# A change to a kernel

A Trainium2 kernel in Tile. Each change is traced through the code before it is run; then its result is given, and at the end why.

## The inputs

From the reference program:

~~~python
D_MODEL = 1024
BATCH = 1
SEQ = 256
DEPTH = 2
HEAD_DIM = 64
N_ATTN_HEADS = 8
N_KV_GROUPS = 2
GQA_RATIO = N_ATTN_HEADS // N_KV_GROUPS
ATTN_WIDTH = N_ATTN_HEADS * HEAD_DIM
N_MLP_GROUPS = 8
MLP_WIDTH = N_MLP_GROUPS * HEAD_DIM
MIX_WIDTH = ATTN_WIDTH + MLP_WIDTH
KV_WIDTH = N_KV_GROUPS * HEAD_DIM
N_BRANCH = 3
GATE_WIDTH = N_ATTN_HEADS * N_BRANCH
IN_SIZES = [ATTN_WIDTH] + [KV_WIDTH] * 6 + [GATE_WIDTH, MLP_WIDTH, MLP_WIDTH]
IN_WIDTH = ATTN_WIDTH + 6 * KV_WIDTH + GATE_WIDTH + 2 * MLP_WIDTH
ROT_DIM = HEAD_DIM // 4
ROPE_THETA = 500000.0
CMP_LEN = 32
CMP_STRIDE = 16
CMP_HIDDEN = 256
SEL_LEN = 64
N_SELECT = 16
WINDOW = 512
Q_BLOCK = 128
CHUNK = 128
D_FF = 2816
CONV_WIDTH = 3
PLE_DIM = 256
NORM_EPS = 1e-6
NEG = -1e30
FORCED = 1e9
kernel_name = "hybrid_nsa_gmlp_convffn_trunk"
_drawn_inputs = setup_inputs
def setup_inputs(seed: int = 0) -> dict:
    key = jax.random.key(seed)
    ks = jax.random.split(key, 32)
    L = DEPTH
    def nrm(k, shape, scale):
        return jax.random.normal(k, shape, dtype=jnp.float32) * scale
    def gain(k, shape):
        return 1.0 + nrm(k, shape, 0.05)
    return {
        "x": nrm(ks[0], (BATCH, SEQ, D_MODEL), 1.0),
        "p": nrm(ks[1], (DEPTH, BATCH, SEQ, PLE_DIM), 1.0),
        "pre_mix_g": gain(ks[2], (L, D_MODEL)),
        "w_in": nrm(ks[3], (L, D_MODEL, IN_WIDTH), D_MODEL ** -0.5),
        "cmp_pe": nrm(ks[4], (L, 2, CMP_LEN, HEAD_DIM), 0.1),
        "cmp_w1": nrm(ks[5], (L, 2, CMP_LEN * HEAD_DIM, CMP_HIDDEN), (CMP_LEN * HEAD_DIM) ** -0.5),
        "cmp_b1": nrm(ks[6], (L, 2, CMP_HIDDEN), 0.02),
        "cmp_w2": nrm(ks[7], (L, 2, CMP_HIDDEN, HEAD_DIM), CMP_HIDDEN ** -0.5),
        "cmp_b2": nrm(ks[8], (L, 2, HEAD_DIM), 0.02),
        "gmlp_ln_g": gain(ks[9], (L, MLP_WIDTH)),
        "gmlp_ln_b": nrm(ks[10], (L, MLP_WIDTH), 0.02),
        "gmlp_ws": nrm(ks[11], (L, N_MLP_GROUPS, CHUNK, CHUNK), 0.5 * CHUNK ** -0.5),
        "gmlp_bs": 1.0 + nrm(ks[12], (L, N_MLP_GROUPS, CHUNK), 0.1),
        "attn_out_g": gain(ks[13], (L, ATTN_WIDTH)),
        "mlp_out_g": gain(ks[14], (L, MLP_WIDTH)),
        "w_o": nrm(ks[15], (L, MIX_WIDTH, D_MODEL), MIX_WIDTH ** -0.5),
        "post_mix_g": gain(ks[16], (L, D_MODEL)),
        "pre_ffn_g": gain(ks[17], (L, D_MODEL)),
        "w_up": nrm(ks[18], (L, D_MODEL, 2 * D_FF), D_MODEL ** -0.5),
        "conv_w": nrm(ks[19], (L, CONV_WIDTH, 2 * D_FF), CONV_WIDTH ** -0.5),
        "conv_b": nrm(ks[20], (L, 2 * D_FF), 0.02),
        "w_down": nrm(ks[21], (L, D_FF, D_MODEL), D_FF ** -0.5),
        "post_ffn_g": gain(ks[22], (L, D_MODEL)),
        "ple_norm_g": gain(ks[23], (L, D_MODEL)),
        "w_ple_gate": nrm(ks[24], (L, D_MODEL, D_MODEL), D_MODEL ** -0.5),
        "w_ple_proj": nrm(ks[25], (L, PLE_DIM, D_MODEL), PLE_DIM ** -0.5),
    }
def setup_inputs(seed=0):
    import zlib
    import numpy as np
    out = dict(_drawn_inputs(seed))
    spreads = {}
    factors = {'cmp_b1': 3.416, 'gmlp_ln_g': 5.071, 'gmlp_ln_b': 23.874, 'ple_norm_g': 7.337}
    for name, (base, spread) in spreads.items():
        noise = np.random.default_rng([zlib.crc32(name.encode()), seed]).standard_normal(out[name].shape)
        drawn = base * np.exp(spread * noise) if base else spread * noise
        out[name] = __import__('jax').numpy.asarray(drawn.astype(out[name].dtype))
    for name, factor in factors.items():
        out[name] = (out[name] * factor).astype(out[name].dtype)
    return out
~~~

## The kernel

This version passes the check below.

~~~python
from contextlib import ExitStack
import numpy as np
import concourse.bass as bass
import concourse.tile as tile
from concourse import mybir
from concourse._compat import with_exitstack
F32 = mybir.dt.float32
F32R = mybir.dt.float32r
BF = mybir.dt.bfloat16
AF = mybir.ActivationFunctionType
ALU = mybir.AluOpType
P = 128
L = 2
S = 256
D = 1024
NF = 22
EPS = 1e-6
NEG = -1e30
QCOLS = [h * 64 + d for j in range(4) for h in (j, j + 4) for d in range(64)]
HEADS = [h for j in range(4) for h in (j, j + 4)]
GCOLS = [h * 3 + b for b in range(3) for h in HEADS]
C_KV = list(range(512, 768)) + list(range(768, 896)) + list(range(1024, 1152))
C_Q = QCOLS
C_V = list(range(896, 1024)) + list(range(1152, 1280)) + [1280 + c for c in GCOLS]
C_U = list(range(1304, 1816))
C_G = list(range(1816, 2328))
PAR = {}
_o = 0
for _n, _w in (("bs", 8), ("pe", 32), ("b1", 4), ("conv_w", 132), ("conv_b", 44), ("w2", 256), ("b2", 128)):
    PAR[_n] = (_o, _w)
    _o += _w
NPAR = _o
ROW = {}
_o = 0
for _n, _w in (("pre_mix", 1024), ("ln_g", 512), ("ln_b", 512), ("mlp_out", 512), ("attn_out", 512),
               ("post_mix", 1024), ("pre_ffn", 1024), ("post_ffn", 1024), ("ple", 1024)):
    ROW[_n] = (_o, _w)
    _o += _w
NROW = _o
CST = {}
_o = 0
for _n, _w in (("cos", 32), ("sin", 32), ("ccos", 16), ("csin", 16), ("mask", 256), ("cmask", 32),
               ("cones", 32), ("blk", 8), ("fold", 128), ("ident", 128)):
    CST[_n] = (_o, _w)
    _o += _w
NCST = _o
CHUNKS = []
CHUNKS += [(k, 2048) for k in (("KV", 0), ("KV", 1), ("Q", 0), ("Q", 1), ("G", 0), ("G", 1), ("w1", 0, 0), ("w1", 0, 1),
                               ("U", 0), ("U", 1), ("w1", 1, 0), ("w1", 1, 1))]
CHUNKS += [(("V", 0), 1120), (("V", 1), 1120)]
CHUNKS += [(("wo", i), 2048) for i in (2, 3, 0, 1)]
CHUNKS += [(("proj",), 2048)]
LAG = 7
TAIL = 3
FFN = []
_d = 0
for _f in range(NF):
    FFN.append(("up", _f))
    if _f >= LAG and (_f - LAG) % 2 == 1 and _d < 11 - TAIL:
        FFN.append(("down", _d))
        _d += 1
FFN += [("down", i) for i in range(_d, 11)]
CHUNKS += [(k, 2048) for k in FFN]
CHUNKS += [(("gate", n, i), 2048) for n in range(2) for i in range(2)]
NCH = len(CHUNKS)
CIDX = {c[0]: i for i, c in enumerate(CHUNKS)}
COFF = []
_o = 0
for _l in range(L):
    for _k, _w in CHUNKS:
        COFF.append(_o)
        _o += P * _w
WTOT = _o
HL_BUFS = 5
RAW_BUFS = 3
M_BUFS = 16
G_BUFS = 6
QX = (7, 7)
NUP = 0
XA = 3
TK = (0, 0, 0)
FINE = False
AX = (5, 1)
EL, TL, VL = 1, 2, 3
EV = 4
FL = [1.0] * 20
@with_exitstack
def tile_trunk(ctx: ExitStack, tc: tile.TileContext, x, pT, wst, par, rows, wsT, cst, out):
    nc = tc.nc
    E = ctx.enter_context
    keep = E(tc.tile_pool(name="keep", bufs=1))
    rawp = E(tc.tile_pool(name="rawp", bufs=RAW_BUFS))
    hlp = E(tc.tile_pool(name="hlp", bufs=HL_BUFS))
    parp = E(tc.tile_pool(name="parp", bufs=2))
    mp = E(tc.tile_pool(name="mp", bufs=M_BUFS))
    gp = E(tc.tile_pool(name="gp", bufs=G_BUFS))
    x0p = E(tc.tile_pool(name="x0p", bufs=1))
    kp = E(tc.tile_pool(name="kp", bufs=1))
    x1p = E(tc.tile_pool(name="x1p", bufs=1))
    sm = E(tc.tile_pool(name="sm", bufs=16))
    psp = E(tc.tile_pool(name="psp", bufs=8, space=bass.MemoryType.PSUM))
    E(tc.manual_schedule())
    cnt = [0]
    def nm(s):
        cnt[0] += 1
        return f"{s}_{cnt[0]}"
    def m(cols=512, dt=F32):
        return mp.tile([P, cols], dt, tag="m", name=nm("m"))
    def grow():
        return gp.tile([P, 512], F32, tag="g", name=nm("g"))
    def ps():
        return psp.tile([P, 512], F32, tag="ps", name=nm("ps"))
    def small(c=1):
        return sm.tile([P, c], F32, tag=f"s{c}", name=nm("s"), bufs={1: 16, 2: 16, 6: 2, 8: 6}.get(c, 4 if c < 48 else 2))
    raws, hls = {}, {}
    st = {"dma": 0, "split": 0, "col": 0, "fine": False, "old": 0, "tick": 0}
    finished = set()
    pend = []
    NT = L * NCH
    def emit_dma(parts=1):
        i = st["dma"]
        if i >= NT:
            return
        w = CHUNKS[i % NCH][1]
        r = rawp.tile([P, 2048], F32, tag="raw", name=nm("raw"))
        src = wst[COFF[i]:COFF[i] + P * w].rearrange("(p c) -> p c", p=P)
        for j in range(parts):
            a, b = j * w // parts, (j + 1) * w // parts
            nc.sync.dma_start(r[:, a:b], src[:, a:b])
        raws[i] = r
        st["dma"] += 1
    def split_high():
        i = st["split"]
        w = CHUNKS[i % NCH][1]
        a = st["col"]
        if a == 0:
            hls[i] = hlp.tile([P, 2, 2048], F32R, tag="hl", name=nm("hl"))
        b = a + (512 if st["fine"] else 1024)
        if b + 256 > w:
            b = w
        nc.scalar.activation(hls[i][:, 0, a:b], raws[i][:, a:b], AF.Copy)
        pend.append((i, a, b, b == w))
        st["col"] = b
        if b == w:
            st["col"] = 0
            st["split"] += 1
    def split_low():
        i, a, b, last = pend.pop(0)
        r, t = raws[i], hls[i]
        nc.vector.tensor_tensor(t[:, 1, a:b], r[:, a:b], t[:, 0, a:b].bitcast(F32), op=ALU.subtract)
        if last:
            raws.pop(i)
            emit_dma()
    def can_split():
        return st["split"] < NT and st["split"] - st["old"] < HL_BUFS
    def tick():
        st["tick"] += 1
        if st["fine"] or st["tick"] % 2 == 0:
            if pend:
                split_low()
            if can_split():
                split_high()
    def wget(l, key):
        i = l * NCH + CIDX[key]
        while st["split"] <= i:
            assert can_split(), (key, st)
            split_high()
        while pend and pend[0][0] <= i:
            split_low()
        return hls[i]
    def wdone(l, *keys):
        for key in keys:
            finished.add(l * NCH + CIDX[key])
        while st["old"] in finished:
            hls.pop(st["old"])
            st["old"] += 1
    h = keep.tile([P, 2, D], F32, name="h")
    cs = keep.tile([P, NCST], F32, name="cs")
    nc.sync.dma_start(h[:, 0], x[0:P, :])
    nc.sync.dma_start(cs, cst)
    def load_par(l):
        pt = parp.tile([P, NPAR], F32, tag="par", name=nm("par"))
        nc.sync.dma_start(pt, par[l])
        return pt
    def load_row(l, name):
        o, w = ROW[name]
        g = [grow() for _ in range(w // 512)]
        for i, v in enumerate(g):
            nc.sync.dma_start(v, rows[l, o + i * 512:o + (i + 1) * 512].partition_broadcast(P))
        return g
    g_in = load_row(0, "pre_mix")
    emit_dma(4)
    nc.sync.dma_start(h[:, 1], x[P:2 * P, :])
    for _ in range(RAW_BUFS - 1):
        emit_dma()
    pt = load_par(0)
    def C(n):
        o, w = CST[n]
        return cs[:, o:o + w]
    ident = C("ident")
    nhalf = keep.tile([P, 1], F32, name="nhalf")
    nc.vector.memset(nhalf, -0.5)
    junk = keep.tile([P, 512], BF, name="junk")
    sc = keep.tile([P, 2, 128], F32, name="sc")
    def new_x0():
        return x0p.tile([P, 2, 8, S], F32R, tag="x0", name=nm("X0"))
    X0 = new_x0()
    def load_ws(l):
        ws = [grow(), grow()]
        for i in range(2):
            nc.sync.dma_start(ws[i], wsT[l, :, i * 512:(i + 1) * 512])
            v = ws[i].rearrange("p (g t) -> p g t", g=4)
            nc.gpsimd.affine_select(v, v, pattern=[[0, 4], [1, P]], compare_op=ALU.is_ge, fill=0.0,
                                    base=0, channel_multiplier=-1)
        return ws
    def square_mean(src, acc):
        nc.scalar.activation(junk, src, AF.Square, scale=1.0 / 32, accum_out=acc)
    def rstd_of(ss, n):
        v = small()
        if n == 2:
            nc.vector.tensor_scalar(v, ss[:, 0:1], ss[:, 1:2], EPS, op0=ALU.add, op1=ALU.add)
        else:
            nc.vector.tensor_scalar(v, ss[:, 0:1], 2.0, EPS, op0=ALU.mult, op1=ALU.add)
        r = small()
        nc.gpsimd.tensor_tensor(r, v, nhalf, op=ALU.pow)
        return r
    def xpose(src, X, k0, t):
        b = ps()
        for c in range(4):
            nc.tensor.transpose(b[:, c * P:(c + 1) * P], src[:, c * P:(c + 1) * P], ident)
        bv = b.rearrange("p (k t) -> p k t", k=4)
        hi = X[:, 0, k0:k0 + 4, t * P:(t + 1) * P]
        nc.scalar.activation(hi, bv, AF.Copy)
        nc.vector.tensor_tensor(X[:, 1, k0:k0 + 4, t * P:(t + 1) * P], bv, hi.bitcast(F32), op=ALU.subtract)
    def mm3(o, X, k, t, w, start, stop):
        xh = X[:, 0, k, t * P:(t + 1) * P]
        xl = X[:, 1, k, t * P:(t + 1) * P]
        nc.tensor.matmul(o, xh, w[0], start=start, stop=False)
        nc.tensor.matmul(o, xh, w[1], start=False, stop=False)
        nc.tensor.matmul(o, xl, w[0], start=False, stop=stop)
    def norm_stat(t):
        ss = small(2)
        for n in range(2):
            square_mean(h[:, t, n * 512:(n + 1) * 512], ss[:, n:n + 1])
        return rstd_of(ss, 2)
    def gained(t, g):
        y = [m(), m()]
        for n in range(2):
            nc.vector.tensor_tensor(y[n], h[:, t, n * 512:(n + 1) * 512], g[n], op=ALU.mult)
        return y
    def xpose2(y, X, t):
        for n in range(2):
            xpose(y[n], X, 4 * n, t)
    def post_update(t, banks, gb):
        ss = small(2)
        tmp = [m(), m()]
        for n in range(2):
            square_mean(banks[n], ss[:, n:n + 1])
            nc.vector.tensor_tensor(tmp[n], banks[n], gb[n], op=ALU.mult)
        r = rstd_of(ss, 2)
        for n in range(2):
            hv = h[:, t, n * 512:(n + 1) * 512]
            nc.vector.scalar_tensor_tensor(hv, tmp[n], r, hv, op0=ALU.mult, op1=ALU.add)
    def rope(v, n, cos, sin, p=P):
        ab = m()[:p, :n * 32].rearrange("p (s n d) -> p s n d", s=2, n=n)
        a, b = ab[:, 0], ab[:, 1]
        nc.vector.tensor_tensor(a, v[:, :, 0:16], cos.unsqueeze(1).to_broadcast([p, n, 16]), op=ALU.mult)
        nc.vector.tensor_tensor(b[:, :, 0:8], v[:, :, 8:16], sin[:, 0:8].unsqueeze(1).to_broadcast([p, n, 8]),
                                op=ALU.mult)
        nc.vector.tensor_tensor(b[:, :, 8:16], v[:, :, 0:8], sin[:, 8:16].unsqueeze(1).to_broadcast([p, n, 8]),
                                op=ALU.mult)
        nc.vector.tensor_tensor(v[:, :, 0:16], a, b, op=ALU.add)
    def trans(o, ap):
        k = ap.shape[0]
        nc.tensor.transpose(o, ap, ident[:k, :k])
    def G(n):
        o, w = PAR[n]
        return pt[:, o:o + w]
    xpose2(gained(0, g_in), X0, 0)
    rs = [norm_stat(0), None]
    y_in = gained(1, g_in)
    rs[1] = norm_stat(1)
    for l in range(L):
        early = x1p.tile([P, 4, 1024], F32, tag="x1", name=nm("early"))
        kT = kp.tile([P, 2, 2, 528], F32R, tag="kt", name=nm("kT"))
        F = early[:, 0].rearrange("p (c t) -> p c t", c=4)
        def win(key, t, done, w=512, hooks={}):
            box = []
            def unit(k):
                if k == 0:
                    box.append(ps())
                W = wget(l, (key, k // 4))
                c0 = (k % 4) * w
                mm3(box[0][:, :w], X0, k, t, (W[:, 0, c0:c0 + w], W[:, 1, c0:c0 + w]), k == 0, k == 7)
                if k % 4 == 3 and t == 1:
                    wdone(l, (key, k // 4))
                if k == 7:
                    done(box.pop())
                if k in hooks:
                    hooks[k]()
            return [(w / 800.0, lambda k=k: unit(k)) for k in range(8)]
        todo = []
        due = [0.0, 0.0]
        def run(units, ticks=True):
            for c, u in units:
                u()
                due[1] += c if ticks else 0.0
                while due[1] >= 0.64:
                    due[1] -= 0.64
                    tick()
        def fill(c):
            due[0] += c
            while todo and due[0] > 0:
                due[0] -= todo[0][0]
                run([todo.pop(0)])
            due[0] = min(due[0], 0.0)
        def drain():
            fill(1e6)
            due[0] = 0.0
        def d4(z):
            return z.rearrange("p (n s d) -> p n s d", n=8, s=2)
        def heads_evac(z, t, o, n0):
            v = d4(z)
            nc.scalar.activation(v[:, :, 0, :], o.rearrange("p (n d) -> p n d", n=8), AF.Copy, scale=rs[t])
            rope(v[:, n0:, 0, :], 8 - n0, C("cos")[:, t * 16:(t + 1) * 16], C("sin")[:, t * 16:(t + 1) * 16])
            nc.vector.tensor_copy(v[:, :, 1, :], v[:, :, 0, :])
        def k_trans(t, z):
            b = ps()
            for c in range(4):
                trans(b[:, c * P:(c + 1) * P], z[:, c * P:(c + 1) * P])
            b2 = ps()
            for gi in range(2):
                for i, br in enumerate((0, 1) if t == 0 else (1, 0)):
                    c = 4 + br * 2 + gi
                    trans(b2[:, (gi * 2 + i) * P:(gi * 2 + i + 1) * P], z[:, c * P:(c + 1) * P])
            bv = b.rearrange("p (c t) -> p c t", c=4)
            nc.scalar.activation(F[0:64, :, t * P:(t + 1) * P], bv[0:64], AF.Copy)
            if t == 0:
                nc.scalar.activation(F[64:128, :, 0:127], bv[64:128, :, 1:128], AF.Copy)
            else:
                nc.scalar.activation(F[64:128, :, 127:255], bv[64:128], AF.Copy)
            o0 = 256 if t == 0 else 0
            b2v = b2.rearrange("p (g c) -> p g c", g=2)
            hi = kT[:, 0, :, o0:o0 + 256]
            nc.scalar.activation(hi, b2v, AF.Copy)
            nc.vector.tensor_tensor(kT[:, 1, :, o0:o0 + 256], b2v, hi.bitcast(F32), op=ALU.subtract)
        q2 = [None, None]
        def q_trans(t, z):
            q2[t] = [m(512, F32R), m(512, F32R)]
            bs = [ps(), ps()]
            for i in range(8):
                trans(bs[i // 4][:, (i % 4) * P:(i % 4 + 1) * P], z[:, i * P:(i + 1) * P])
            for half in range(2):
                qv = q2[t][half]
                nc.scalar.activation(qv, bs[half], AF.Copy)
                nc.vector.tensor_tensor(qv[64:128], bs[half][64:128], qv[64:128].bitcast(F32), op=ALU.subtract)
        zkv = [early[:, 1], early[:, 2]]
        zq = early[:, 3]
        run(win("KV", 0, lambda o: heads_evac(zkv[0], 0, o, 4), hooks={QX[l]: lambda: xpose2(y_in, X0, 1)}))
        ln = load_row(l, "ln_g") + load_row(l, "ln_b")
        ws = load_ws(l)
        run(win("KV", 1, lambda o: heads_evac(zkv[1], 1, o, 4), hooks={5: lambda: k_trans(0, zkv[0])}))
        run(win("Q", 0, lambda o: heads_evac(zq, 0, o, 0), hooks={5: lambda: k_trans(1, zkv[1])}))
        vn = [m(), m()]
        ug = [None, None]
        def gmlp_v(t, o):
            v = m()
            nc.scalar.activation(v, o, AF.Gelu_apprx_tanh, scale=rs[t])
            return v
        def gmlp_ln(t, v):
            bst = small(6)
            nc.vector.bn_stats(bst, v)
            mv = small(2)
            nc.vector.bn_aggr(mv, bst)
            ve = small()
            nc.vector.tensor_scalar(ve, mv[:, 1:2], EPS, None, op0=ALU.add)
            r = small()
            nc.gpsimd.tensor_tensor(r, ve, nhalf, op=ALU.pow)
            nc.vector.tensor_scalar(v, v, mv[:, 0:1], r, op0=ALU.subtract, op1=ALU.mult)
            nc.vector.tensor_tensor(v, v, ln[0], op=ALU.mult)
            for i in range(2):
                nc.vector.tensor_tensor(
                    vn[i].rearrange("p (g c d) -> p g c d", g=4, c=2)[:, :, t, :],
                    v[:, i * 256:(i + 1) * 256].rearrange("p (g d) -> p g d", g=4),
                    ln[1][:, i * 256:(i + 1) * 256].rearrange("p (g d) -> p g d", g=4), op=ALU.add)
        def gmlp_u(t, o):
            ug[t] = m()
            nc.scalar.activation(ug[t], o, AF.Gelu_apprx_tanh, scale=rs[t])
        Xc = [None, None]
        def cmp_x(kv):
            xf = m()
            pe = G("pe")[:, kv * 16:(kv + 1) * 16]
            Xc[kv] = [m(512, F32R), m(512, F32R)]
            xv = xf.rearrange("p (e g n) -> p e g n", e=16, g=2)
            nc.gpsimd.memset(xv[:, :, :, 15:16], 0.0)
            for half in range(2):
                src = F[:, 2 * kv:2 * kv + 2, 16 * half:16 * half + 240].rearrange(
                    "p g (n e two) -> p e g n two", e=8, two=2)[:, :, :, :, 0]
                pv = pe[:, half * 8:(half + 1) * 8].unsqueeze(2).unsqueeze(3).to_broadcast([P, 8, 2, 15])
                nc.vector.tensor_tensor(xv[:, half * 8:(half + 1) * 8, :, 0:15], src, pv, op=ALU.add)
            for half in range(2):
                v = Xc[kv][half].rearrange("p (e s c) -> p e s c", e=8, s=2)
                sv = xf[:, half * 256:(half + 1) * 256].rearrange("p (e c) -> p e c", e=8)
                nc.scalar.activation(v[:, :, 0, :], sv, AF.Copy)
                nc.vector.tensor_tensor(v[:, :, 1, :], sv, v[:, :, 0, :].bitcast(F32), op=ALU.subtract)
        yc = [None, None]
        def cmp_w1(kv):
            box = []
            def unit(j):
                if j == 0:
                    box.append(ps())
                o = box[0]
                for i in range(4 * j, 4 * j + 4):
                    W = wget(l, ("w1", kv, i // 8))
                    xs = Xc[kv][i // 8][:, (i % 8) * 64:(i % 8) * 64 + 64]
                    for s in range(2):
                        nc.tensor.matmul(o[0:64, 0:256], xs, W[:, s, (i % 8) * 256:(i % 8) * 256 + 256],
                                         start=(i == 0 and s == 0), stop=(i == 15 and s == 1))
                if j % 2 == 1:
                    wdone(l, ("w1", kv, j // 2))
                if j == 3:
                    yc[kv] = m()
                    nc.scalar.activation(yc[kv][0:64, 0:256], o[0:64, 0:256], AF.Copy)
                    box.pop()
            return [(0.86, lambda j=j: unit(j)) for j in range(4)]
        def cmp_hid(kv, y):
            o = ps()
            n = 32 if kv == 0 else 128
            hh = m()
            for c in range(2):
                nc.tensor.matmul(o[:, c * P:c * P + n], y[0:64, c * P:(c + 1) * P], C("fold")[0:64, 0:n],
                                 start=True, stop=True)
            for c in range(2):
                nc.scalar.activation(hh[:, c * P:c * P + n], o[:, c * P:c * P + n], AF.Gelu_apprx_tanh,
                                     bias=G("b1")[:, kv * 2 + c:kv * 2 + c + 1])
            return hh
        zv = [None, None]
        gates = small(48)
        def gate_of(t):
            return gates[:, t * 24:(t + 1) * 24]
        def v_evac(t, o):
            zv[t] = m()
            nc.scalar.activation(zv[t][:, 0:280], o[:, 0:280], AF.Copy, scale=rs[t])
            nc.scalar.activation(gate_of(t), zv[t][:, 256:280], AF.Tanh, scale=0.5)
            nc.gpsimd.tensor_scalar(gate_of(t), gate_of(t), 0.5, 0.5, op0=ALU.mult, op1=ALU.add)
        def half_stat(src, g):
            ss = small(2)
            square_mean(src, ss[:, 0:1])
            r = rstd_of(ss, 1)
            nc.vector.scalar_tensor_tensor(src, src, r, g, op0=ALU.mult, op1=ALU.mult)
        scr = [None]
        A = [dict(sums=small(16)) for _ in range(2)]
        def att_S(t, hp):
            gi = hp % 2
            at = A[t]
            qq = q2[t][hp // 4][:, (hp % 4) * P:(hp % 4 + 1) * P]
            b = ps()
            if t == 0:
                sp = m()
                sx, p = sp[:, 0:256], sp[:, 256:512]
            else:
                if hp == 0:
                    scr[0] = x0p.tile([P, 8, 512], F32, tag="x0", name=nm("scr"))
                sx, p = scr[0][:, hp % 2], scr[0][:, 2 + hp % 2]
            mn = small(2)
            c0 = 256 if t == 0 else 0
            for i in range(2):
                nc.tensor.matmul(b[:, c0:512], qq, kT[:, i, gi, c0:512], start=(i == 0), stop=(i == 1))
            if t == 0:
                srcs = [b[:, 256:384], b[:, 384:512]]
                dst = [sx[:, 0:128], sx[:, 128:256]]
                msk = C("mask")[:, 0:128]
            else:
                win1 = b[:, 0:128]
                srcs = [b[:, 128:384].rearrange("p (b c) -> p b c", b=2),
                        bass.AP(tensor=win1.tensor, offset=win1.offset,
                                ap=[list(win1.ap[0]), [384, 2], [1, 128]])]
                dst = [sx[:, i * 256:(i + 1) * 256].rearrange("p (b c) -> p b c", b=2) for i in range(2)]
                msk = C("mask").rearrange("p (b c) -> p b c", b=2)
            for i in range(2):
                nc.vector.tensor_tensor_reduce(dst[i], srcs[i], msk, -0.125, 3e38, ALU.add, ALU.min,
                                               mn[:, i:i + 1])
            at["s", hp] = sx, mn, p
        def att_E(t, hp):
            at = A[t]
            sx, mn, p = at.pop(("s", hp))
            n = 128 if t == 0 else 256
            for i in range(2):
                nc.scalar.activation(p[:, i * n:(i + 1) * n], sx[:, i * n:(i + 1) * n], AF.Exp, scale=-1.0,
                                     bias=mn[:, i:i + 1], accum_out=at["sums"][:, i * 8 + hp:i * 8 + hp + 1])
            at["p", hp] = p
        def att_T(t, hp):
            at = A[t]
            p = at.pop(("p", hp))
            nb = 2 if t == 0 else 4
            b = ps()
            for i in range(nb):
                nc.tensor.transpose(b[:, i * P:(i + 1) * P], p[:, i * P:(i + 1) * P], ident)
            pT_ = m() if t == 0 else scr[0][:, 4 + hp % 3]
            if t == 0 or hp % 4 < EV:
                nc.scalar.activation(pT_[:, 0:nb * P], b[:, 0:nb * P], AF.Copy)
            else:
                nc.vector.tensor_copy(pT_[:, 0:nb * P], b[:, 0:nb * P])
            at["pt", hp] = pT_
        def att_V(t, hp):
            at = A[t]
            gi = hp % 2
            if hp % 4 == 0:
                at["ob"] = ps()
            ob = at["ob"]
            pT_ = at.pop(("pt", hp))
            for br in range(2):
                o = ob[:, br * 256 + (hp % 4) * 64:br * 256 + (hp % 4) * 64 + 64]
                c0 = br * 128 + gi * 64
                if t == 0:
                    nc.tensor.matmul(o, pT_[:, br * P:(br + 1) * P], zv[0][:, c0:c0 + 64], start=True, stop=True)
                else:
                    for i, kt in enumerate((1, 0)):
                        nc.tensor.matmul(o, pT_[:, (br * 2 + i) * P:(br * 2 + i + 1) * P], zv[kt][:, c0:c0 + 64],
                                         start=(i == 0), stop=(i == 1))
        def att_O(t, q0):
            at = A[t]
            ob = at["ob"]
            if q0 == 0:
                at["ao"] = m()
            cf = small(8)
            cv = cf.rearrange("p (b n) -> p b n", b=2)
            sums = at["sums"].rearrange("p (b n) -> p b n", b=2)[:, :, q0:q0 + 4]
            nc.vector.reciprocal(cv, sums)
            gt = gate_of(t).rearrange("p (b n) -> p b n", b=3)[:, 1:3, q0:q0 + 4]
            nc.vector.tensor_tensor(cv, cv, gt, op=ALU.mult)
            tmp = m() if t == 0 else scr[0][:, 7]
            nc.vector.tensor_tensor(tmp.rearrange("p (n d) -> p n d", n=8), ob.rearrange("p (n d) -> p n d", n=8),
                                    cf.unsqueeze(2).to_broadcast([P, 8, 64]), op=ALU.mult)
            nc.vector.tensor_tensor(at["ao"][:, q0 * 64:q0 * 64 + 256], tmp[:, 0:256], tmp[:, 256:512], op=ALU.add)
        def att_C(t):
            at = A[t]
            b = ps()
            for hp in range(8):
                qq = q2[t][hp // 4][:, (hp % 4) * P:(hp % 4 + 1) * P]
                nc.tensor.matmul(b[:, hp * 32:(hp + 1) * 32].rearrange("p (i n) -> p i n", i=2), qq,
                                 kT[:, :, hp % 2, 512:528], start=True, stop=True)
            sv = sc[:, t].rearrange("p (h n) -> p h n", h=8)
            bv = b[:, 0:256].rearrange("p (h i n) -> p h i n", h=8, i=2)
            nc.vector.tensor_tensor(sv, bv[:, :, 0], C("cmask")[:, t * 16:(t + 1) * 16].unsqueeze(1).to_broadcast(
                [P, 8, 16]), op=ALU.add)
            nc.vector.tensor_tensor(sv, sv, bv[:, :, 1], op=ALU.add)
        def att_cmp(t):
            at = A[t]
            s3 = sc[:, t].rearrange("p (h n) -> p h n", h=8)
            mx = small(8)
            nc.vector.tensor_reduce(mx, s3, axis=mybir.AxisListType.X, op=ALU.max)
            nc.vector.tensor_tensor(s3, s3, mx.unsqueeze(2).to_broadcast([P, 8, 16]), op=ALU.subtract)
            nc.scalar.activation(sc[:, t], sc[:, t], AF.Exp, scale=0.125)
            on = C("cones")[:, t * 16:(t + 1) * 16].unsqueeze(1).to_broadcast([P, 8, 16])
            nc.vector.tensor_tensor(s3, s3, on, op=ALU.mult)
            s8 = small(8)
            nc.vector.tensor_reduce(s8, s3, axis=mybir.AxisListType.X, op=ALU.add)
            nc.vector.tensor_scalar(s8, s8, 1e-30, None, op0=ALU.max)
            c8 = small(8)
            nc.vector.reciprocal(c8, s8)
            nc.vector.tensor_tensor(c8, c8, gate_of(t)[:, 0:8], op=ALU.mult)
            nc.vector.tensor_tensor(s3, s3, c8.unsqueeze(2).to_broadcast([P, 8, 16]), op=ALU.mult)
        def att_cmpT(t):
            at = A[t]
            b = ps()
            nc.tensor.transpose(b[:, 0:P], sc[:, t], ident)
            at["pc"] = m()
            nc.vector.tensor_copy(at["pc"][:, 0:P], b[:, 0:P])
        def att_cmpV(t):
            at = A[t]
            at["oc"] = ps()
            nc.tensor.matmul(at["oc"], at["pc"][:, 0:P], vbd[0], start=True, stop=True)
        def att_end(t):
            at = A[t]
            nc.vector.tensor_tensor(at["ao"], at["ao"], at["oc"], op=ALU.add)
            half_stat(at["ao"], g_attn[0])
        def att_x(t):
            xpose(A[t].pop("ao"), X1, 0, t)
            A[t].clear()
        mixo = {}
        def wo_unit(t, k, n):
            if t not in mixo:
                mixo[t] = [ps(), ps()]
            W = wget(l, ("wo", k // 2))
            c0 = (k % 2) * 1024 + n * 512
            mm3(mixo[t][n], X1, k, t, (W[:, 0, c0:c0 + 512], W[:, 1, c0:c0 + 512]), k == 4, k == 3)
        def steps(hooks, early_s):
            seq = [(t, hp) for t in range(2) for hp in range(8)]
            for i in range(16 + VL):
                if early_s <= i < 16:
                    att_S(*seq[i])
                if 0 <= i - EL < 16:
                    att_E(*seq[i - EL])
                if 0 <= i - TL < 16:
                    att_T(*seq[i - TL])
                if i in hooks:
                    hooks[i]()
                fill(FL[i])
                if 0 <= i - VL < 16:
                    t, hp = seq[i - VL]
                    att_V(t, hp)
                    if hp % 4 == 3:
                        att_O(t, hp - 3)
        kc = [None]
        def cmp_k(hid):
            kc[0] = m()
            v = kc[0]
            oc = ps()
            for c in range(2):
                nc.tensor.matmul(oc[0:32, 0:64], hid[:, c * P:c * P + 32], G("w2")[:, c * 64:(c + 1) * 64],
                                 start=(c == 0), stop=(c == 1))
            nc.vector.tensor_tensor(v[0:32, 0:64], oc[0:32, 0:64], G("b2")[0:32, 0:64], op=ALU.add)
            rope(v[0:32, 0:64].rearrange("p (n d) -> p n d", n=1), 1, C("ccos")[0:32], C("csin")[0:32], p=32)
            nc.vector.tensor_copy(v[0:32, 64:128], v[0:32, 0:64])
        def cmp_kT():
            oc = ps()
            trans(oc[:, 0:32], kc[0][0:32, 0:128])
            ocv = oc[:, 0:32].rearrange("p (g n) -> p g n", g=2)
            nc.scalar.activation(kT[:, 0, :, 512:528], ocv, AF.Copy)
            nc.vector.tensor_tensor(kT[:, 1, :, 512:528], ocv, kT[:, 0, :, 512:528].bitcast(F32), op=ALU.subtract)
        vbd = [None]
        def cmp_v(hid):
            oc = ps()
            for c in range(2):
                nc.tensor.matmul(oc[:, 0:64], hid[:, c * P:(c + 1) * P], G("w2")[:, 128 + c * 64:128 + (c + 1) * 64],
                                 start=(c == 0), stop=(c == 1))
            vc = m()
            nc.vector.tensor_tensor(vc[:, 0:64], oc[:, 0:64], G("b2")[:, 64:128], op=ALU.add)
            vbd[0] = m()
            nc.vector.tensor_tensor(vbd[0].rearrange("p (b d) -> p b d", b=8),
                                    vc[:, 0:64].unsqueeze(1).to_broadcast([P, 8, 64]),
                                    C("blk").unsqueeze(2).to_broadcast([P, 8, 64]), op=ALU.mult)
        gv = [None, None]
        hid = [None, None]
        def put(d, i, v):
            d[i] = v
        st["fine"] = FINE
        run(win("Q", 1, lambda o: heads_evac(zq, 1, o, 0), hooks={3: lambda: q_trans(0, zq)}))
        run(win("G", 0, lambda o: put(gv, 0, gmlp_v(0, o)), hooks={3: lambda: q_trans(1, zq)}))
        run(win("G", 1, lambda o: put(gv, 1, gmlp_v(1, o)), hooks={1: lambda: cmp_x(0)}))
        run(cmp_w1(0))
        run(win("U", 0, lambda o: gmlp_u(0, o),
                hooks={0: lambda: cmp_x(1), 1: lambda: put(hid, 0, cmp_hid(0, yc[0])), 3: lambda: gmlp_ln(0, gv[0]),
                       5: lambda: cmp_k(hid[0]), 6: lambda: gmlp_ln(1, gv[1])}))
        run(cmp_w1(1))
        run(win("U", 1, lambda o: gmlp_u(1, o),
                hooks={0: lambda: cmp_kT(), 1: lambda: put(hid, 1, cmp_hid(1, yc[1])), 3: lambda: att_C(0),
                       4: lambda: cmp_v(hid[1]), 5: lambda: (att_C(1), att_S(0, 0)), 6: lambda: att_S(0, 1)}))
        g_mlp = load_row(l, "mlp_out")
        g_attn = load_row(l, "attn_out")
        mixb = [None, None]
        def mixing():
            for i in range(2):
                mixb[i] = ps()
                for gg in range(4):
                    nc.tensor.matmul(mixb[i][:, gg * P:(gg + 1) * P], ws[i][:, gg * P:(gg + 1) * P],
                                     vn[i][:, gg * P:(gg + 1) * P], start=True, stop=True)
        def mixed(t):
            for i in range(2):
                ov = mixb[i].rearrange("p (g c d) -> p g c d", g=4, c=2)
                bs = G("bs")[:, i * 4:(i + 1) * 4].unsqueeze(2).to_broadcast([P, 4, 64])
                dst = mlp[t][:, i * 256:(i + 1) * 256].rearrange("p (g d) -> p g d", g=4)
                mx = m()[:, 0:256].rearrange("p (g d) -> p g d", g=4)
                nc.vector.tensor_tensor(mx, ov[:, :, t, :], bs, op=ALU.add)
                nc.vector.tensor_tensor(dst, mx, dst, op=ALU.mult)
            half_stat(mlp[t], g_mlp[0])
        pp = {}
        ppt = []
        pf = grow()
        nc.sync.dma_start(pf, pT[l])
        ph, pl = m(512, F32R), m(512, F32R)
        def p_split():
            nc.scalar.activation(ph, pf, AF.Copy)
            nc.vector.tensor_tensor(pl, pf, ph.bitcast(F32), op=ALU.subtract)
        def proj(t, n):
            W = wget(l, ("proj",))
            o = ps()
            for k in range(2):
                xh = ph[:, k * 256 + t * P:k * 256 + (t + 1) * P]
                xl = pl[:, k * 256 + t * P:k * 256 + (t + 1) * P]
                c0 = k * 1024 + n * 512
                hi, lo = W[:, 0, c0:c0 + 512], W[:, 1, c0:c0 + 512]
                nc.tensor.matmul(o, xh, hi, start=(k == 0), stop=False)
                nc.tensor.matmul(o, xh, lo, start=False, stop=False)
                nc.tensor.matmul(o, xl, hi, start=False, stop=(k == 1))
            if not ppt:
                ppt.append(kp.tile([P, 4, 512], F32, tag="kt", name=nm("pp")))
            pp[t, n] = ppt[0][:, t * 2 + n]
            nc.scalar.activation(pp[t, n], o, AF.Copy, scale=0.5)
            if (t, n) == (1, 1):
                wdone(l, ("proj",))
        mlp = ug
        X1 = x1p.tile([P, 2, 8, S], F32R, tag="x1", name=nm("X1"))
        todo += win("V", 0, lambda o: v_evac(0, o), 280)
        todo += win("V", 1, lambda o: v_evac(1, o), 280)
        def w_o(t, k0, outer=False, hooks={}):
            def unit(k, n):
                wo_unit(t, k, n)
                if t == 1 and k % 2 == 1 and n == 1:
                    wdone(l, ("wo", k // 2))
                if (k, n) in hooks:
                    hooks[k, n]()
            kn = [(k, n) for k in range(k0, k0 + 4) for n in range(2)]
            if outer:
                kn.sort(key=lambda v: v[1])
            return [(0.64, lambda k=k, n=n: unit(k, n)) for k, n in kn]
        gpost, gffn = [], []
        def mlp_x(t):
            if t == 1:
                gpost.extend(load_row(l, "post_mix"))
                gffn.extend(load_row(l, "pre_ffn"))
            xpose(mlp[t], X1, 4, t)
            todo.extend(w_o(t, 4))
        def cmp_out(t):
            att_cmpV(t)
            att_end(t)
        steps({0: mixing, 2: lambda: mixed(0), 3: lambda: mixed(1), 4: lambda: mlp_x(0), 5: lambda: mlp_x(1),
               6: lambda: att_cmp(0), 8: lambda: att_cmpT(0), 9: lambda: att_cmp(1), 11: lambda: att_cmpT(1),
               12: lambda: cmp_out(0), 14: lambda: att_x(0), 17: lambda: att_cmpV(1)}, 2)
        p_split()
        att_end(1)
        drain()
        def mix_update(t):
            post_update(t, mixo[t], gpost)
            r = norm_stat(t)
            y = [m(), m()]
            for n in range(2):
                nc.vector.scalar_tensor_tensor(y[n], h[:, t, n * 512:(n + 1) * 512], r, gffn[n],
                                               op0=ALU.mult, op1=ALU.mult)
            return y
        run(w_o(0, 0, hooks={(3, 0): lambda: att_x(1)}), TK[0])
        ya = mix_update(0)
        X0 = new_x0()
        run(w_o(1, 0, True, hooks={(XA, 1): lambda: xpose2(ya, X0, 0)}), TK[1])
        yb = mix_update(1)
        for t in range(2):
            for n in range(2):
                proj(t, n)
                if TK[2]:
                    tick()
                    tick()
        st["fine"] = False
        gT = {}
        cw = G("conv_w")
        cb = G("conv_b")
        def up_mm(f, o, t0, t1):
            W = wget(l, ("up", f))
            for s in range(2):
                ov = o[:, s * 256 + t0 * P:s * 256 + t1 * P]
                for k in range(8):
                    c0 = k * 256 + s * 128
                    hi, lo = W[:, 0, c0:c0 + 128], W[:, 1, c0:c0 + 128]
                    xh, xl = X0[:, 0, k, t0 * P:t1 * P], X0[:, 1, k, t0 * P:t1 * P]
                    nc.tensor.matmul(ov, hi, xh, start=(k == 0), stop=False)
                    nc.tensor.matmul(ov, hi, xl, start=False, stop=False)
                    nc.tensor.matmul(ov, lo, xh, start=False, stop=(k == 7))
                    if k % 2 == 1 and (t1 - t0 == 2 or k % 4 == 3):
                        tick()
            if t1 == 2:
                wdone(l, ("up", f))
        def up(f, o=None):
            if o is None:
                o = ps()
                up_mm(f, o, 0, 2)
            c = m()
            for s in range(2):
                ci = s * NF + f
                nc.scalar.activation(c[:, s * 256:(s + 1) * 256], o[:, s * 256:(s + 1) * 256], AF.Identity,
                                     bias=cb[:, ci:ci + 1], scale=cw[:, 88 + ci:88 + ci + 1])
            for s in range(2):
                ci = s * NF + f
                cv = c[:, s * 256:(s + 1) * 256]
                ov = o[:, s * 256:(s + 1) * 256]
                nc.vector.scalar_tensor_tensor(cv[:, 1:256], ov[:, 0:255], cw[:, 44 + ci:45 + ci], cv[:, 1:256],
                                               op0=ALU.mult, op1=ALU.add)
                nc.vector.scalar_tensor_tensor(cv[:, 2:256], ov[:, 0:254], cw[:, ci:ci + 1], cv[:, 2:256],
                                               op0=ALU.mult, op1=ALU.add)
                if s == 0:
                    sl = m()
                    nc.scalar.activation(sl[:, 0:256], cv, AF.Silu)
            nc.vector.tensor_tensor(c[:, 256:512], c[:, 256:512], sl[:, 0:256], op=ALU.mult)
            gt = m(512, F32R)
            nc.scalar.activation(gt[:, 0:256], c[:, 256:512], AF.Copy)
            nc.vector.tensor_tensor(gt[:, 256:512], c[:, 256:512], gt[:, 0:256].bitcast(F32), op=ALU.subtract)
            gT[f] = gt
        fo = [[ps(), ps()] for _ in range(2)]
        def down_unit(f, t, n):
            W = wget(l, ("down", f // 2))
            xh = gT[f][:, t * P:(t + 1) * P]
            xl = gT[f][:, 256 + t * P:256 + (t + 1) * P]
            c0 = (f % 2) * 1024 + n * 512
            hi, lo = W[:, 0, c0:c0 + 512], W[:, 1, c0:c0 + 512]
            nc.tensor.matmul(fo[t][n], xh, hi, start=(f == 0), stop=False)
            nc.tensor.matmul(fo[t][n], xh, lo, start=False, stop=False)
            nc.tensor.matmul(fo[t][n], xl, hi, start=False, stop=(f == NF - 1))
        T0 = 11 - TAIL
        uo = [ps() for _ in range(NUP)]
        for f in range(NUP):
            up_mm(f, uo[f], 0, 1)
        xpose2(yb, X0, 1)
        for f in range(NUP):
            up_mm(f, uo[f], 1, 2)
            up(f, uo[f])
        for kind, i in FFN:
            if kind == "up":
                if i >= NUP:
                    up(i)
                if i == NF - 6:
                    gpost = load_row(l, "post_ffn")
                    gple = load_row(l, "ple")
            elif i < T0:
                for t in range(2):
                    for f in (2 * i, 2 * i + 1):
                        for n in range(2):
                            down_unit(f, t, n)
                            tick()
                wdone(l, ("down", i))
        npt = load_par(l + 1) if l + 1 < L else None
        yp = None
        for t in range(2):
            for n in range(2):
                for f in range(2 * T0, NF):
                    down_unit(f, t, n)
                    if t == 1 and n == 1 and f % 2 == 1:
                        wdone(l, ("down", f // 2))
                    tick()
                    if t == 1 and n == 1 and f == 2 * T0 + 3:
                        xpose2(yp, X1, 0)
            post_update(t, fo[t], gpost)
            yp = gained(t, gple)
            if t == 0:
                rg = [norm_stat(0), None]
        hr = [small(), small()]
        nc.vector.tensor_scalar(hr[0], rg[0], 0.5, None, op0=ALU.mult)
        rg[1] = norm_stat(1)
        nc.vector.tensor_scalar(hr[1], rg[1], 0.5, None, op0=ALU.mult)
        def gate(t, n, hooks={}):
            o = ps()
            for c in range(2):
                W = wget(l, ("gate", n, c))
                for kk in range(4):
                    k = c * 4 + kk
                    mm3(o, X1, k, t, (W[:, 0, kk * 512:(kk + 1) * 512], W[:, 1, kk * 512:(kk + 1) * 512]),
                        k == 0, k == 7)
                    if t == 1 and kk == 3:
                        wdone(l, ("gate", n, c))
                    tick()
                    if k in hooks:
                        hooks[k]()
            th = m()
            nc.scalar.activation(th, o, AF.Tanh, scale=hr[t])
            nc.vector.scalar_tensor_tensor(th, th, 1.0, pp[t, n], op0=ALU.add, op1=ALU.mult)
            hv = h[:, t, n * 512:(n + 1) * 512]
            nc.vector.tensor_tensor(hv, hv, th, op=ALU.add)
            if l + 1 == L:
                nc.sync.dma_start(out[t * P:(t + 1) * P, n * 512:(n + 1) * 512], hv)
        gate(0, 0)
        if l + 1 < L:
            g_in = load_row(l + 1, "pre_mix")
        gate(0, 1, hooks={3: lambda: xpose2(yp, X1, 1)})
        if l + 1 < L:
            y0 = gained(0, g_in)
            rs = [norm_stat(0), None]
        gate(1, 0)
        gate(1, 1, hooks={1: lambda: xpose2(y0, X0, 0)} if l + 1 < L else {})
        if l + 1 < L:
            y_in = gained(1, g_in)
            rs[1] = norm_stat(1)
            pt = npt
def _rope_tables(pos):
    inv = (np.float32(500000.0) ** (-np.arange(8, dtype=np.float32) / np.float32(8))).astype(np.float32)
    ang = pos.astype(np.float32)[:, None] * inv[None, :]
    c, s = np.cos(ang).astype(np.float32), np.sin(ang).astype(np.float32)
    return np.concatenate([c, c], 1), np.concatenate([-s, s], 1)
def _constants():
    c = np.zeros((P, NCST), np.float32)
    def put(n, a):
        o, w = CST[n]
        c[:a.shape[0], o:o + w] = a
    cos, sin = _rope_tables(np.arange(S))
    put("cos", np.concatenate([cos[:P], cos[P:]], 1))
    put("sin", np.concatenate([sin[:P], sin[P:]], 1))
    n = np.arange(P) % 16
    ccos, csin = _rope_tables(n * 16 + 31)
    put("ccos", ccos)
    put("csin", csin)
    q = np.arange(P)
    mask = np.zeros((P, 256), np.float32)
    mask[:, :P] = np.where(q[None, :] <= q[:, None], 0.0, NEG)
    put("mask", mask)
    ok = [(np.arange(16)[None, :] * 16 + 31) <= (t * P + q)[:, None] for t in range(2)]
    ok = np.concatenate(ok, 1)
    put("cmask", np.where(ok, 0.0, NEG).astype(np.float32))
    put("cones", ok.astype(np.float32))
    put("blk", (q[:, None] // 16 == np.arange(8)[None, :]).astype(np.float32))
    put("fold", (np.arange(64)[:, None] % 32 == q[None, :] % 32).astype(np.float32))
    put("ident", np.eye(P, dtype=np.float32))
    return c
def _chunk(a, key, l):
    n = key[0]
    if n in ("G", "U", "KV", "Q", "V"):
        cols = {"G": C_G, "U": C_U, "KV": C_KV, "Q": C_Q, "V": C_V}[n]
        w = a["w_in"][l][key[1] * 512:(key[1] + 1) * 512][:, cols]
        return w.reshape(4, P, len(cols)).transpose(1, 0, 2).reshape(P, -1)
    if n == "w1":
        w = a["cmp_w1"][l, key[1]].reshape(16, P, 256)[key[2] * 8:(key[2] + 1) * 8]
        return w.transpose(1, 0, 2).reshape(P, -1)
    if n == "wo":
        w = a["w_o"][l]
        rows = QCOLS + list(range(512, 1024))
        w = w[rows][key[1] * 256:(key[1] + 1) * 256]
        return w.reshape(2, P, 1024).transpose(1, 0, 2).reshape(P, -1)
    if n == "proj":
        return a["w_ple_proj"][l].reshape(2, P, 1024).transpose(1, 0, 2).reshape(P, -1)
    if n == "up":
        f = key[1]
        w = a["w_up"][l].reshape(8, P, 2, NF, P)[:, :, :, f]
        return w.transpose(1, 0, 2, 3).reshape(P, -1)
    if n == "down":
        w = a["w_down"][l][key[1] * 256:(key[1] + 1) * 256]
        return w.reshape(2, P, 1024).transpose(1, 0, 2).reshape(P, -1)
    w = a["w_ple_gate"][l][key[2] * 512:(key[2] + 1) * 512, key[1] * 512:(key[1] + 1) * 512]
    return w.reshape(4, P, 512).transpose(1, 0, 2).reshape(P, -1)
def _layout(inputs):
    a = {k: np.asarray(v) for k, v in inputs.items()}
    wst = np.empty((WTOT,), np.float32)
    for l in range(L):
        for i, (key, w) in enumerate(CHUNKS):
            o = COFF[l * NCH + i]
            wst[o:o + P * w] = _chunk(a, key, l).reshape(-1)
    par = np.zeros((L, P, NPAR), np.float32)
    def put(l, n, v):
        o, w = PAR[n]
        par[l, :, o:o + w] = v
    for l in range(L):
        put(l, "bs", a["gmlp_bs"][l].T)
        put(l, "pe", a["cmp_pe"][l].reshape(2, 16, P).transpose(2, 0, 1).reshape(P, 32))
        put(l, "b1", a["cmp_b1"][l].reshape(4, P).T)
        put(l, "conv_w", a["conv_w"][l].reshape(132, P).T)
        put(l, "conv_b", a["conv_b"][l].reshape(44, P).T)
        put(l, "w2", a["cmp_w2"][l].reshape(4, P, 64).transpose(1, 0, 2).reshape(P, 256))
        put(l, "b2", np.broadcast_to(a["cmp_b2"][l].reshape(1, 128), (P, 128)))
    rows = np.concatenate([a["pre_mix_g"], a["gmlp_ln_g"], a["gmlp_ln_b"], a["mlp_out_g"],
                           a["attn_out_g"][:, QCOLS], a["post_mix_g"], a["pre_ffn_g"], a["post_ffn_g"],
                           a["ple_norm_g"]], 1)
    wsT = a["gmlp_ws"].transpose(0, 3, 1, 2).reshape(L, P, 1024)
    pT = a["p"][:, 0].transpose(0, 2, 1).reshape(L, 2, P, S).transpose(0, 2, 1, 3).reshape(L, P, 512)
    arrs = dict(x=a["x"][0], pT=pT, wst=wst, par=par, rows=rows, wsT=wsT, cst=_constants())
    return {k: np.ascontiguousarray(v) for k, v in arrs.items()}
def kernel(**inputs):
    import concourse.bacc as _bacc
    from concourse.bass_utils import run_bass_kernel_spmd as _run
    nc = _bacc.Bacc("TRN2", target_bir_lowering=False, num_devices=1)
    arrays, args = {}, []
    for name, a in _layout(inputs).items():
        arrays[f"in_{name}_dram"] = a
        args.append(nc.dram_tensor(f"in_{name}_dram", a.shape, mybir.dt.from_np(a.dtype), kind="ExternalInput").ap())
    args.append(nc.dram_tensor("out_0_dram", (S, D), F32, kind="ExternalOutput").ap())
    with tile.TileContext(nc) as tc:
        tile_trunk(tc, *args)
    r = _run(nc, [arrays], core_ids=[0])
    return r.results[0]["out_0_dram"].reshape(1, S, D)
~~~

## The check

Each version is built for the chip and then run in the instruction-level simulator with its race detector on. The run must end, and the outputs must be finite and agree with the reference within bounds. A version can fail by a data race, a semaphore race, a deadlock, NaN or inf, wrong values, a read of memory that it has not written, or a refusal by the build. The simulator fills memory that was never written with NaN and refuses most reads of bytes that still belong to an earlier tile. Tile gives a tile its slot at its first write; tiles of one tag take their slots in the order in which the code first writes them, while other ready work may be reordered; a deadlock over slots is found when the kernel is built.

## Change 1, to the kernel above

~~~diff
--- before.py
+++ after.py
@@ -77,10 +77,12 @@
 G_BUFS = 6
 QX = (7, 7)
 NUP = 0
-XA = 3
+XA = (3, 0)
+NPJ = 0
+HK = (0, 1, 3, 5, 6, 8, 7, 9, 10, 11, 12, 14, 16)
 TK = (0, 0, 0)
 FINE = False
-AX = (5, 1)
+AX = (7, 0)
 EL, TL, VL = 1, 2, 3
 EV = 4
 FL = [1.0] * 20
@@ -461,7 +463,7 @@
             else:
                 if hp == 0:
                     scr[0] = x0p.tile([P, 8, 512], F32, tag="x0", name=nm("scr"))
-                sx, p = scr[0][:, hp % 2], scr[0][:, 2 + hp % 2]
+                sx, p = scr[0][:, hp % 2], scr[0][:, 2 + hp % 3]
             mn = small(2)
             c0 = 256 if t == 0 else 0
             for i in range(2):
@@ -496,7 +498,7 @@
             b = ps()
             for i in range(nb):
                 nc.tensor.transpose(b[:, i * P:(i + 1) * P], p[:, i * P:(i + 1) * P], ident)
-            pT_ = m() if t == 0 else scr[0][:, 4 + hp % 3]
+            pT_ = m() if t == 0 else scr[0][:, 5 + hp % 2]
             if t == 0 or hp % 4 < EV:
                 nc.scalar.activation(pT_[:, 0:nb * P], b[:, 0:nb * P], AF.Copy)
             else:
@@ -707,18 +709,24 @@
             return [(0.64, lambda k=k, n=n: unit(k, n)) for k, n in kn]
         gpost, gffn = [], []
         def mlp_x(t):
-            if t == 1:
+            xpose(mlp[t], X1, 4, t)
+            if t == 0:
+                todo.extend(w_o(0, 4))
+                todo.extend(pj[:NPJ])
+            else:
                 gpost.extend(load_row(l, "post_mix"))
                 gffn.extend(load_row(l, "pre_ffn"))
-            xpose(mlp[t], X1, 4, t)
-            todo.extend(w_o(t, 4))
+        def att_x0():
+            att_x(0)
+            todo.extend(w_o(0, 0))
         def cmp_out(t):
             att_cmpV(t)
             att_end(t)
-        steps({0: mixing, 2: lambda: mixed(0), 3: lambda: mixed(1), 4: lambda: mlp_x(0), 5: lambda: mlp_x(1),
-               6: lambda: att_cmp(0), 8: lambda: att_cmpT(0), 9: lambda: att_cmp(1), 11: lambda: att_cmpT(1),
-               12: lambda: cmp_out(0), 14: lambda: att_x(0), 17: lambda: att_cmpV(1)}, 2)
-        p_split()
+        pj = [(1.28, lambda t=t, n=n: proj(t, n)) for t in range(2) for n in range(2)]
+        steps({HK[0]: mixing, HK[1]: lambda: mixed(0), HK[2]: lambda: mlp_x(0), HK[3]: p_split,
+               HK[4]: lambda: att_cmp(0), HK[5]: lambda: att_cmpT(0), HK[6]: lambda: mixed(1), HK[7]: lambda: cmp_out(0),
+               HK[8]: lambda: mlp_x(1), HK[9]: att_x0, HK[10]: lambda: att_cmp(1),
+               HK[11]: lambda: att_cmpT(1), HK[12]: lambda: att_cmpV(1)}, 2)
         att_end(1)
         drain()
         def mix_update(t):
@@ -729,17 +737,12 @@
                 nc.vector.scalar_tensor_tensor(y[n], h[:, t, n * 512:(n + 1) * 512], r, gffn[n],
                                                op0=ALU.mult, op1=ALU.mult)
             return y
-        run(w_o(0, 0, hooks={(3, 0): lambda: att_x(1)}), TK[0])
         ya = mix_update(0)
+        run(w_o(1, 4, hooks={AX: lambda: att_x(1)}), TK[0])
         X0 = new_x0()
-        run(w_o(1, 0, True, hooks={(XA, 1): lambda: xpose2(ya, X0, 0)}), TK[1])
+        run(w_o(1, 0, True, hooks={XA: lambda: xpose2(ya, X0, 0)}), TK[1])
         yb = mix_update(1)
-        for t in range(2):
-            for n in range(2):
-                proj(t, n)
-                if TK[2]:
-                    tick()
-                    tick()
+        run(pj[NPJ:], TK[2])
         st["fine"] = False
         gT = {}
         cw = G("conv_w")
~~~

### Trace

1. Hunks in order.
   - Constants: `XA` becomes `(3, 0)`. `NPJ = 0` and a 13-entry `HK` are new. `AX = (7, 0)` was unused and is now used.
   - `att_S`: for t=1, p moves to `scr[0][:, 2 + hp % 3]`, in the tile of tag "x0".
   - `att_T`: for t=1, pT_ moves to `scr[0][:, 5 + hp % 2]`.
   - `mlp_x`: the xpose comes first, `w_o(0, 4)` is queued for t=0 only, and the gain rows load for t=1 (tag "g", 6 slots).
   - `att_x0` is new and queues `w_o(0, 0)`. `pj` is new.
   - The `steps` hooks move, with `p_split` among them (tag "m", 16 slots).
   - After `drain()`: the direct `w_o(0, 0)` run goes, `w_o(1, 4)` is run directly with `att_x(1)` as a hook, and proj runs through `pj`.

2. Hook keys. Are any two dictionary keys equal, so that one hook is lost? The values 0, 1, 3, 5, 6, 8, 7, 9, 10, 11, 12, 14, 16 are distinct, and `range(16 + VL)` covers 0 to 18. Every hook runs. The map is: mixing 0, mixed(0) 1, mlp_x(0) 3, p_split 5, att_cmp(0) 6, mixed(1) 7, att_cmpT(0) 8, cmp_out(0) 9, mlp_x(1) 10, att_x0 11, att_cmp(1) 12, att_cmpT(1) 14, att_cmpV(1) 16.

3. Scratch rows. Do they overlap? sx uses rows 0 and 1, p uses 2 to 4, pT_ uses 5 and 6, and tmp uses 7. These are disjoint within 8. For hp=3 p returns to row 2, whose hp=0 reader is T at i=10, while S(1,3) comes at i=11. For pT_, row 5 is rewritten by T(1,2) at i=12, and V(1,0) reads it at i=11. Program order puts each read before the reuse, and the tile's tracked accesses carry the waits.

4. V units and the x0 slot. `scr` is first written at i=8. The V windows are 16 units of 0.35. The fills at i=0 to 4 take 3 units each, 15 in all, and i=5 takes the last. The old X0 is therefore no longer read by i=8. zv[0] exists from the fill of i=2, before att_V(0,0) at i=3. zv[1] is ready at i=5, before its first use at i=11. Gates for t=0 exist before att_cmp(0) at 6.

5. Accumulation order in the output product. `mm3(..., k == 4, k == 3)` needs k=4..7 before k=0..3. For t=0, `w_o(0, 4)` is queued at i=3 and `w_o(0, 0)` at i=11. For t=1 the direct runs go 4 and then 0. Both n banks begin at k=4, so the flags match the order.

6. Weight buffers. wo chunks are stored in the order 2, 3, 0, 1 and are released only by t=1. Could `wget` of wo 1 fail its assert? With V finished, `old` is the index of wo 2. wo 1 is `old+3`, and its split starts at a difference of 3, below 5. proj at difference 4 also fits, and up 0 must wait until w_o(1,4) releases wo 2. No assertion follows.

7. Tag "g". At i=10 four rows are loaded. g_mlp was last read by mixed(1) at 7 and pf by p_split at 5. g_attn is still live, so there are 5 tiles against 6 slots. ws and ln were read earlier.

8. Tag "m", with 16 slots. Near i=6 the live tiles are: three q2 tiles (q2[0][0] has its last read in att_S(0,3)), ug[1], vbd, two sp, one or two pT_, ph and pl, two zv, ao, tmp. That is about 14. At i=7 with mx it is again about 14. No slot deadlock shows here.

9. PSUM. At i=7 the live banks are two mixb, two mixo[0], one ob, and one each for att_S and att_T: 7 of 8. Later mixb goes and oc appears. That fits.

10. Producers of ao against the moved `cmp_out(0)`. In the body of step i the order is S, E, T, hook, fill, V, O. `att_O` runs under `if 0 <= i - VL < 16` when `hp % 4 == 3`, with VL=3.
    - First trip: hp=3 gives i=6. `att_O(0, 0)` allocates `at["ao"] = m()` and writes `at["ao"][:, q0 * 64:q0 * 64 + 256]`, columns 0 to 255.
    - Second trip: hp=7 gives i=10. `att_O(0, 4)` writes columns 256 to 511, after the hook of step 10.
    - The hook at i=9 is `cmp_out(0)`, which calls `att_cmpV(0)` and then `att_end(0)`: `nc.vector.tensor_tensor(at["ao"], at["ao"], at["oc"], op=ALU.add)` over all 512 columns.

    Does anything write ao columns 256 to 511 before i=9? `ao` is created only in att_O with q0 == 0, and the only other writers are att_end itself and half_stat inside it. None fills the upper half. Before the change the hook sat at 12, after i=10.

11. Could scheduling rescue step 10? Dependencies follow the order in which the code issues accesses: the read at i=9 precedes the write at i=10, which makes the write a successor of the read. VectorE takes both from one FIFO queue, as the Trainium skill's PSUM page states for that queue. The read is therefore made on every schedule, of bytes that this tile has never written. The slot is one of 16 of tag "m", reused many times by then, so the bytes hold an earlier tile's data.

12. What follows if the read were allowed: half_stat would square the stale half into the row statistic and scale all columns. att_O(0,4) would then overwrite columns 256 to 511 with unnormalised values that lack the compressed branch, and `att_x(0)` at i=11 would transpose them. The values would be wrong too, but this comes after the read.

13. Remaining places. att_cmpT(0) at 8 follows att_cmp(0) at 6, and cmpV(0) at 9 follows cmpT. For t=1: cmp 12, cmpT 14, cmpV 16, then `att_end(1)` after the loop, past att_O(1,4) at i=18. `AX` (7,0) is a key in `w_o(1, 4)`, so att_x(1) runs before the k=0..3 products read X1 for t=1. `XA` (3,0) is a key in `w_o(1, 0, True)`, and the new X0 is written after the last scr reader. pp takes the "kt" slot after all kT readers, since NPJ is 0.

14. Weighing. The slot and bank counts give no build deadlock, and the flags and weights hold. The certain fault is `att_end(0)` at step 9 reading ao columns 256 to 511, which att_O(0,4) writes only at step 10. The forecast is that the simulator refuses this read as another tile's or unwritten data. Wrong values or NaN would only be its consequence if it were let through.

Verdict before the run: it reads memory that it has not written, or goes out of bounds (chance of passing: 3 in 100).

### Result

The version read memory that it had not written, or went out of bounds.

~~~text
RuntimeError: Attempt to read data for sbuf tensor m_182_982 (id: 143) accessed memory that's potentially conflicting with
  - m_9_116 (line 110, id: 19)
~~~

## Trying a fix

Step 10 found it. The read of m_182 fits `att_end(0)` reading all of `ao` at hook 9; its unwritten upper half conflicts with the earlier tag "m" tile m_9. The slip is `HK[7]` = 9; `cmp_out(0)` needs 11 or later, and `att_x0` must follow.

~~~diff
--- before.py
+++ after.py
@@ -80,5 +80,5 @@
 XA = (3, 0)
 NPJ = 0
-HK = (0, 1, 3, 5, 6, 8, 7, 9, 10, 11, 12, 14, 16)
+HK = (0, 1, 3, 5, 6, 8, 7, 11, 10, 13, 12, 14, 16)
 TK = (0, 0, 0)
 FINE = False
~~~

`att_O(0, 4)` completes `ao` in step 10, `cmp_out(0)` reads it at 11, and `att_x0` transposes it at 13 before queueing `w_o(0, 0)`. The 13 keys stay distinct. Holding `pc` until 11 adds no peak: tag "m" counts at most 15 of 16, around step 7, and PSUM at most 7 of 8. `drain()` finishes the later product before `mix_update(0)`. A miscount of slots is the main remaining risk, and a small one. Chance of passing: 90 in 100.

The patched version passed the check.

The pass confirms the order: both `att_O` writes of `ao` now precede `att_end(0)`. It cures the fault, though the patched version was not run on a chip. Given up is part of the advance: `cmp_out(0)` and `att_x0` run two steps later than the change asked, at 11 and 13, so `w_o(0, 0)` is queued from 13. Both stay one step earlier than before the change. No other hook needed mending.

## Why change 1 failed

The rule comes from the check: most reads of bytes that still belong to an earlier tile are refused, and this VectorE read was. A hook of `steps` runs before `att_V` and `att_O` of the same step, so a reader of the whole `ao` may sit at step 11 at the earliest. Before the change, `cmp_out(0)` at 12 met this.

By the code a chip would be harmed too (not run): stale data would enter the row statistic.

The trace in hindsight. The forecast was right. Step 10 decided it, by placing `att_O(0, 4)` at i = 10 after the hook at 9; step 11 said why no schedule could put the write first. Step 12 names only a consequence, not a second fault; the patched version does not have it. That version also settles the doubts over the "m", "g" and PSUM slots, for its own order only, where `cmp_out(0)` and `att_x0` alone have moved.

To carry over. When a hook is moved earlier in a software-pipelined loop, find the step at which each part of the tile it reads is written, counting the lag and whether the hook runs before or after that write within a step.
